# A change to a kernel

A Trainium2 kernel in raw Bass. Each change is traced through the code before it is run; then its result is given, and at the end why.

## The inputs

From the reference program:

~~~python
D_MODEL = 1024
BATCH = 1
SEQ = 256
DEPTH = 2
N_MIXERS = 2
N_EVEN = (DEPTH + 1) // 2
N_ODD = DEPTH // 2
NORM_EPS = 1e-6
RWKV_HEAD_DIM = 64
RWKV_HEADS = D_MODEL // RWKV_HEAD_DIM
LORA_DECAY = 64
LORA_AAA = 64
LORA_MV = 32
LORA_GATE = 160
LNX_EPS = 64e-5
N_SHIFT_MIX = 6
S5_GROUP = 16
S5_GROUPS = D_MODEL // S5_GROUP
S5_STATE = 64
S5_DT_MIN = 1e-3
S5_DT_MAX = 1e-1
S5_EIG_MAX = -1e-4
D_FF = 2816
N_EXPERTS = 8
TOP_K = 2
D_EXPERT = 3584
MOE_BLOCK = 256
kernel_name = 'rwkv7_s5_moe_hybrid'
~~~

The reference program's inputs, by name, type and shape:

~~~text
x: float32 [1, 256, 1024]
norm_mix: float32 [2, 1024]
norm_ffn: float32 [2, 1024]
final_norm: float32 [1024]
rwkv_mu: float32 [1, 6, 1024]
rwkv_w_rkv: float32 [1, 3, 1024, 1024]
rwkv_w0: float32 [1, 1024]
rwkv_w1: float32 [1, 1024, 64]
rwkv_w2: float32 [1, 64, 1024]
rwkv_a0: float32 [1, 1024]
rwkv_a1: float32 [1, 1024, 64]
rwkv_a2: float32 [1, 64, 1024]
rwkv_g1: float32 [1, 1024, 160]
rwkv_g2: float32 [1, 160, 1024]
rwkv_k_k: float32 [1, 1024]
rwkv_k_a: float32 [1, 1024]
rwkv_r_k: float32 [1, 16, 64]
rwkv_lnx_w: float32 [1, 1024]
rwkv_lnx_b: float32 [1, 1024]
rwkv_w_o: float32 [1, 1024, 1024]
rwkv_v0: float32 [0, 1024]
rwkv_v1: float32 [0, 1024, 32]
rwkv_v2: float32 [0, 32, 1024]
s5_lam_re: float32 [1, 64, 64]
s5_lam_im: float32 [1, 64, 64]
s5_log_step: float32 [1, 64]
s5_b_re: float32 [1, 64, 64, 16]
s5_b_im: float32 [1, 64, 64, 16]
s5_c_re: float32 [1, 64, 16, 64]
s5_c_im: float32 [1, 64, 16, 64]
s5_d: float32 [1, 1024]
s5_w_glu: float32 [1, 1024, 2048]
s5_b_glu: float32 [1, 2048]
ffn_gate: float32 [1, 1024, 2816]
ffn_up: float32 [1, 1024, 2816]
ffn_down: float32 [1, 2816, 1024]
moe_router: float32 [1, 1024, 8]
moe_gate: float32 [1, 8, 1024, 3584]
moe_up: float32 [1, 8, 1024, 3584]
moe_down: float32 [1, 8, 3584, 1024]
~~~

## The kernel

This version passes the check below. Parts that the changes do not touch are left out, as marked.

~~~python
from contextlib import ExitStack
import math
import numpy as np
import concourse.bass as bass
from concourse import mybir
F32 = mybir.dt.float32
I32 = mybir.dt.int32
U32 = mybir.dt.uint32
ALU = mybir.AluOpType
ACT = mybir.ActivationFunctionType
F32R = mybir.dt.float32r
AX_X = mybir.AxisListType.X
P = 128
D = 1024
T = 256
KC = D // P
HEADS, HD = 16, 64
FF, FE, NEXP = 2816, 3584, 8
STATES = 64
CH = 64
# ... lines 21 to 31 left out
STEP = 4
NQ = 4
CHUNKS = T // STEP
# ... lines 35 to 37 left out
STRIPS = SLOTS // 32
GROUPS = FM * STRIPS // 4
RA, RB = 7, 7
# ... lines 41 to 56 left out
def shape_constants():
# ... lines 58 to 60 left out
    own, u = s % CH, np.arange(CH)[None, :]
# ... lines 62 to 64 left out
    c[:, C_M2:C_M2 + CH] = own < u
    c[:, C_M2 + CH:C_M2 + 2 * CH] = own <= u
    c[:, C_EYE:C_EYE + CH] = own == u
    for l in range(LEVELS):
        b = 2 ** l
        c[:, C_LVL + l * CH:C_LVL + (l + 1) * CH] = (own // (2 * b) == u // (2 * b)) & (own // b % 2 == 0) & (u // b % 2 == 1)
# ... lines 71 to 79 left out
def build(nc, xT, prm_d, con_d, wsq, wffn, wglu, wmoe, lora1_d, lora2_d, s5p_d, s5b_d, s5c_d, rout_d, out_d):
    with ExitStack() as ctx:
# ... lines 82 to 89 left out
        def S(name):
            if name not in names:
                names[name] = ctx.enter_context(nc.semaphore(name))
            return names[name]
# ... lines 94 to 162 left out
        COS = at("COS", [P, 2 * NQ, T], F32, r(0))
        SIN = at("SIN", [P, 2 * NQ, T], F32, r(8))
# ... lines 165 to 167 left out
        CW = at("CW", [P, STEP + 1, 2, 32, 32], F32, r(16))
        BK2 = at("BK2", [P, 2, 32, 32], F32, r(56))
        BK = [CW[:, STEP], CW[:, 0], BK2[:, :, :, :]]
        MAG = at("MAG", [P, 2 * NQ, T], F32, r(16))
        BBT = [at(f"BBT{n}", [P, 2, KC, P], F32, r(o)) for n, o in enumerate((80, 104, 96, 56))]
        TAP = [at(f"TAP{n}", [P, 4, STEP, 32], F32, off=80 * 1024 + o * 4) for n, o in enumerate((C_RST, C_M2))]
        PQ = at("PQ", [P, NQ, 2, T], F32, 0)
# ... lines 175 to 180 left out
        HN = at("HN", [P, KC, T], F32, r(64))
# ... lines 182 to 193 left out
        S5T = at("S5T", [P, 21, 32], F32, off=r(112) * 1024 + 384)
# ... lines 195 to 218 left out
        PS = ctx.enter_context(nc.psum_tensor("PS", [P, 8, 512], F32))
        ident, ones = CON[:, C_ID:C_ID + P], CON[:, C_ONE:C_ONE + P]
        head_ones = CON[:, C_HEAD:C_HEAD + P]
        def prm(name, j=None):
            o = PARAMS.index(name) * KC
            if j is None:
                return PRM[:, o:o + KC].unsqueeze(2).to_broadcast([P, KC, T])
            return PRM[:, o + j:o + j + 1]
        def half(bank, h):
            return PS[:, bank, h * T:(h + 1) * T]
# ... lines 229 to 248 left out
        strip = lambda q: slice(32 * q, 32 * q + 32)
        ROUNDS = {4: (0, 0), 5: (0, 2), 6: (None, 0), 8: (1, 0), 9: (1, 2), 10: (2, 0), 11: (2, 2), 12: (3, 0), 13: (3, 2)}
        TURNED = (0, 6, 10, 14)
# ... lines 252 to 256 left out
        SPREAD_BANK = {0: 3, 1: 3, 2: 4, 4: 0}
# ... lines 258 to 261 left out
        def spread_scale(n, chunks):
            first = SPREAD_BANK[n]
            return PS[:, first:first + 4, 0:QT].unsqueeze(1).to_broadcast([P, chunks, 4, QT])
# ... lines 265 to 274 left out
        def _(sp):
# ... lines 276 to 278 left out
            def load(n, src):
                dest, landed, _ = item(n)
                sp.dma_start(dest[:, 0:src.shape[1]], src).then_inc(landed, 16)
# ... lines 282 to 303 left out
            sp.wait_ge(S("bu_ps"), 2 * NQ)
# ... lines 305 to 312 left out
            def load_block(b, ex, first=False):
                for p in range(NP + LAG):
                    if p < NP:
                        if p >= RA:
                            sp.wait_ge(S("m_gu"), pair_done(b, p - RA))
                        elif not first:
                            sp.wait_ge(S("m_gu"), pair_done(b - 1, p - RA + NP))
                        elif p >= 3:
                            sp.wait_ge(S("glu_used"), 2 * (p - 3) + 1)
                        load_a(b, p, ex)
                    if p >= LAG:
                        for i in (2 * (p - LAG), 2 * (p - LAG) + 1):
                            if not first or i >= RB:
                                sp.wait_ge(S("m_used"), b * FM + i - RB + 1)
                            elif i == RB - 1:
                                sp.wait_ge(S("glu_used"), NGLU)
                            load_b(b, i, ex)
            sp.wait_ge(S("yq_ps"), KC)
# ... lines 331 to 337 left out
            for g in range(NG):
                pair = slice(2 * g, 2 * g + 2)
                sp.wait_ge(S("n_out"), 24 + 2 * (g + 1))
                sp.dma_start(out_d[:, pair, :], HN[:, pair, :]).then_inc(S("out_sent"), 16)
            sp.wait_ge(S("out_sent"), 16 * NG)
        @block.scalar
        def _(act):
            def square(n, sq, chunks):
                act.activation(flat(sq[:, chunks, :]), flat(HT[:, chunks, :]), ACT.Square).then_inc(S("sq"), 1)
# ... lines 347 to 360 left out
            def project_out(m, part, dest):
                act.wait_ge(S("used"), 4 * m + part + 1)
                act.activation(flat(dest[:, 2 * part:2 * part + 2, :]), PS[:, part % 2, :], ACT.Copy)\
                   .then_inc(S("sq_out"), 1)
            def sigmoids(n):
                act.wait_ge(S("lora2_mm"), n + 1)
                for dest, name, bank in ((SG, "w0", 4), (AG, "a0", 6)):
                    for j in range(4 * n, 4 * n + 4):
                        act.activation(dest[:, j, :], half(bank + j % 4 // 2, j % 2), ACT.Sigmoid, bias=prm(name, j))\
# ... lines 370 to 379 left out
            def input_high(dest, src, ready):
                act.wait_ge(S("mixed"), ready)
                for h in halves:
                    act.activation(flat(dest[:, h, :]), flat(src[:, h, :]), ACT.Copy).then_inc(S("x_hi"), 1)
# ... lines 384 to 425 left out
            for g in range(NG):
                pair = slice(2 * g, 2 * g + 2)
                for n, dest in enumerate((VT, KT, BT)):
                    act.wait_ge(S("t_ps"), 4 * g + n + 1)
                    act.activation(dest[:, pair, :, :].rearrange("p a b c -> p (a b c)"), PS[:, 4 + n, :], ACT.Copy)\
# ... lines 431 to 492 left out
            for n in range(4):
                pair = slice(2 * n, 2 * n + 2)
                act.wait_ge(S("n_out"), 8 + 2 * (n + 1))
# ... lines 496 to 500 left out
            act.activation(S5T[:, 1, :], S5P[:, 2, :], ACT.Exp).then_inc(S("p_act"), 1)
            act.wait_ge(S("p_dve"), 1)
            act.activation(S5T[:, 4, :], S5T[:, 2, :], ACT.Tanh, scale=0.5).then_inc(S("p_act"), 1)
            act.wait_ge(S("p_dve"), 2)
            act.activation(S5T[:, 10, :], S5T[:, 8, :], ACT.Sin, scale=TWO_PI / 2).then_inc(S("p_act"), 1)
            act.activation(S5T[:, 13, :], S5T[:, 8, :], ACT.Sin, scale=TWO_PI).then_inc(S("p_act"), 1)
            def expand(dest, src, m, scale=1.0):
                for h in range(2):
                    own = slice(h * STATES, (h + 1) * STATES)
                    act.activation(dest[own, m, :, 16 * h:16 * h + 16], src[own, m, :, :], ACT.Copy, scale=scale)\
                       .then_inc(S("blk"), 1)
            def turned_back(k, n):
# ... lines 513 to 515 left out
                act.activation(flat(BBT[k][:, n // 2, n % 2 * 4:n % 2 * 4 + 4, :]), PS[:, 3, :], ACT.Copy).then_inc(S("bt_sb"), 1)
# ... lines 517 to 527 left out
            def between(t):
# ... lines 529 to 537 left out
                if t in (2, 7, 8, 10):
                    dest, src, ready = {2: (0, 1, 2), 7: (1, 2, 12), 8: (2, 1, 14), 10: (1, 2, 16)}[t]
# ... lines 540 to 542 left out
                    elif t == 10:
                        act.wait_ge(S("bt_ps"), TURNED[1] + 4)
                    for m in range(2):
                        expand(BK[dest], BD[src], m)
                if t == 9:
                    act.wait_ge(S("bb"), 10)
                    act.wait_ge(S("bt_ps"), 6)
                    expand(CW[:, STEP], CD[0], 0)
                    expand(CW[:, STEP], CD[0], 1, -1.0)
                if t in (16, 20):
                    n = (16, 20).index(t)
                    part = slice(NQ * n, NQ * n + NQ)
                    act.wait_ge(S("table"), NQ * (n + 1))
                    for x in (SIN, COS):
                        act.activation(flat(x[:, part, :]), flat(x[:, part, :]), ACT.Sin, scale=TWO_PI).then_inc(S("trig"), 1)
# ... lines 558 to 577 left out
            for c in range(0, KC, 2):
                act.wait_ge(S("yq_ps"), c + 2)
                act.activation(flat(HN[:, c:c + 2, :]), PS[:, c // 2, :], ACT.Gelu_apprx_tanh).then_inc(S("s_y"), 1)
# ... lines 581 to 604 left out
            def out_high(blocks):
                act.wait_ge(S("m_used"), blocks * FM)
                act.activation(OH[:, 0:768], flat(PS[:, 2:4, :])[0:SLOTS, 0:768], ACT.Copy, scale=GSL[:, 0:1]).then_inc(S("o_hi"), 1)
                for n in range(STRIPS):
                    act.activation(OQ[strip(n), :], flat(PS[:, 2:4, :])[96:128, n * 256:(n + 1) * 256], ACT.Copy).then_inc(S("o_q"), 1)
                act.wait_ge(S("o_q"), blocks * STRIPS)
                act.activation(OH[:, 768:D], OQ[:, :], ACT.Copy, scale=GSL[:, 0:1]).then_inc(S("o_hi"), 1)
            def steps(b, first, last):
                for g in range(GROUPS):
# ... lines 614 to 617 left out
                    if g == 1 and not first:
# ... lines 619 to 642 left out
        def _(pe):
            def keep_busy(count, bank, square=ident):
                for n in range(count):
                    pe.matmul(PS[:, bank, 0:P], square, square, start=True, stop=True)
            def norm_part(n, sq, part, start, stop, per=1):
                pe.wait_ge(S("sq"), (0, 2, 6, 10, 17)[n] + part + 1)
                one = ONE0[:, :] if n == 0 else ones
                for k in range(part * per, part * per + per):
                    for q in range(4):
                        mm = pe.matmul(PS[32 * q:32 * q + 32, SUM_BANK[n], 0:QT], one[:, 0:32], sq[:, k, q * QT:(q + 1) * QT],
                                       start=start and k == 0, stop=stop and k == KC - 1, skip_group_check=True)
# ... lines 654 to 701 left out
            def lora_out(n):
                for j in range(4 * n, 4 * n + 4):
                    for rows, bank in ((slice(0, 64), 4), (slice(64, 128), 6)):
                        mm = pe.matmul(half(bank + j % 4 // 2, j % 2), LORA2[rows, 0, j * P:(j + 1) * P], TL[rows, :],
# ... lines 706 to 709 left out
            for k in range(KC):
                pe.wait_ge(S("mixed"), k + 1)
                for part in range(2):
                    for h in range(2):
                        mm = pe.matmul(half(part, h), item(part)[0][:, h * D + k * P:h * D + (k + 1) * P], XK[:, k, :],
                                       start=k == 0 and h == 0, stop=k == KC - 1, skip_group_check=True)
# ... lines 716 to 721 left out
            for k in range(KC):
                for x, cols in ((XW, slice(0, 64)), (XA, slice(64, 128))):
                    mm = pe.matmul(PS[cols, 2, 0:T], LORA1[:, k, cols], x[:, k, :], start=k == 0, stop=k == KC - 1,
                                   skip_group_check=True)
# ... lines 726 to 735 left out
            def head_sums(src, bank, done):
                for j in range(KC):
                    mm = pe.matmul(half(bank + j // 2, j % 2), head_ones, src[:, j, :], start=True, stop=True)
                mm.then_inc(S(done), 1)
            quarter = lambda n: slice(32 * n, 32 * n + 32)
            def head_sum(j, src, bank):
                cols = slice(C_HSEL + 32 * (j % 2), C_HSEL + 32 * (j % 2) + 32)
                return pe.matmul(PS[quarter(j // 2), bank, 0:T], CON[:, cols], src[:, j, :], start=j % 2 == 0, stop=j % 2 == 1,
                                 skip_group_check=True)
            def spread(j, bank):
                cols = slice(C_SPR + P * (j % 2), C_SPR + P * (j % 2) + P)
                return pe.matmul(half(bank, j % 2), CON[quarter(j // 2), cols], NV[quarter(j // 2), :], start=True, stop=True)
# ... lines 748 to 791 left out
                            cols = (2 * jj + c2) * P
                            tr = pe.transpose(PS[:, 4 + n, cols:cols + P], src[:, 2 * g + jj, c2 * P:(c2 + 1) * P], ident)
                    tr.then_inc(S("t_ps"), 1)
                if g > 0:
                    pe.wait_ge(S("t_sb"), 4 * (g - 1) + 4)
                for jj in range(2):
                    for c2 in range(2):
                        cols = (2 * jj + c2) * P
                        tr = pe.transpose(PS[:, 7, cols:cols + P], flat(AR[:, 2 * g + jj, c2, 0, :, :]), ident)
                tr.then_inc(S("t_ps"), 1)
            def from_keys(g):
                if g >= 2:
                    pe.wait_ge(S("pv_sb"), g - 1)
                for jj, c2, hh in units:
                    n = unit_of(jj, 2 * c2, hh)
                    for odd in range(2):
                        mm = pe.matmul(PS[rows[1 - odd], g % 2, n * CH:(n + 1) * CH], MK[rows[odd], 0, g, n, :],
# ... lines 809 to 818 stand in the diff
                                       ident[rows[odd], rows[odd]], start=True, stop=True)
                mm.then_inc(S("x_ps"), 1)
            def left(l, g):
                m = 4 * (l - 1) + g
                pe.wait_ge(S("lt"), 4 * l + g + 1)
                pe.wait_ge(S("x_sb"), 4 * (l - 1) + g + 1)
                if m >= 2:
                    pe.wait_ge(S("y_sb"), m - 1)
                for n in range(8):
                    for odd in range(2):
                        mm = pe.matmul(PS[rows[1 - odd], m % 2, n * CH:(n + 1) * CH], LT[l % 2][rows[odd], g, n, :],
                                       XI[rows[odd], g, n, :], start=True, stop=True)
                mm.then_inc(S("y_ps"), 1)
            def both(l, g):
                n0 = 4 * l + g
                bank = 2 + 2 * (n0 % 2)
                pe.wait_ge(S("y_sb"), 4 * (l - 1) + g + 1)
                pe.wait_ge(S("z_sb"), z_done(n0 - 2))
                if l < LEVELS - 1:
                    pe.wait_ge(S("x_sb"), n0 - 1)
                for n in range(8):
                    for odd in range(2):
                        other = rows[1 - odd]
                        y, z = YS[other, g, n, :], ZI[other, g, n, :]
                        if l < LEVELS - 1:
                            mx = pe.matmul(PS[rows[odd], bank, n * CH:(n + 1) * CH], z, y, start=True, stop=True)
                        mz = pe.matmul(PS[other, bank + 1, n * CH:(n + 1) * CH], y, z, start=True, stop=True)
# ... lines 846 to 860 left out
            def into_states(g):
# ... lines 862 to 866 left out
                for c in range(3):
                    tok, c2 = rows[c % 2], c // 2
                    for jj in range(2):
                        for hh in range(2):
                            j, n, hc = 2 * g + jj, unit_of(jj, c, hh), slice(hh * HD, (hh + 1) * HD)
                            out = PS[rows[hh], 5 + c, j * CH:(j + 1) * CH]
                            pe.matmul(out, BT[tok, j, c2, hc], ug[tok, g % 2, n, 0, :], start=j == 0, stop=False,
                                      skip_group_check=True)
                            mm = pe.matmul(out, KT[tok, j, c2, hc], VT[tok, j, c2, hc], start=False, stop=True,
                                           skip_group_check=True)
# ... lines 877 to 881 left out
                for jj in range(2):
                    for c in (1, 2, 3):
                        for hh in range(2):
                            j, n, tok, bank = 2 * g + jj, unit_of(jj, c, hh), rows[c % 2], 2 + (c + 1) % 2
                            if c < 3:
                                pe.matmul(PS[rows[hh], bank, jj * CH:(jj + 1) * CH], ug[tok, g % 2, n, 1, :],
                                          BT[tok, j, c // 2, hh * HD:(hh + 1) * HD], start=True, stop=True)
                            cols = P + (jj if c == 2 else 2 * jj + c // 2) * CH
                            mm = pe.matmul(PS[rows[hh], bank, cols:cols + CH], ug[tok, g % 2, n, 1, :], MB[tok, 1, g, n, :],
                                           start=True, stop=True)
                mm.then_inc(S("g_ps"), 1)
            def chain_state(c):
# ... lines 894 to 896 left out
                for j in range(KC):
                    for hh in range(2):
                        mm = pe.matmul(PS[rows[hh], 5 + c, j * CH:(j + 1) * CH], GB[rows[hh], c - 1, j, :], SS[rows[hh], c - 1, j, :],
                                       start=False, stop=True, skip_group_check=True)
                mm.then_inc(S("c_ps"), 1)
            def own_outputs(g, odd):
                if odd:
                    pe.wait_ge(S("own"), g + 1)
                elif g == 0:
                    pe.wait_ge(S("x_sb"), 4 * (LEVELS - 1))
                elif g == 1:
                    pe.wait_ge(S("ug_act"), NG)
                elif g == 2:
# ... lines 910 to 913 left out
                for jj in range(2):
                    for c2 in range(2):
                        for hh in range(2):
# ... lines 917 to 919 left out
                            pe.matmul(out, VT[tok, j, c2, hc], MK[tok, 1, g, n, :], start=jj == 0 and c == 0, stop=False,
                                      skip_group_check=True)
                            mm = pe.matmul(out, PA[g // 2][tok, g % 2, n, 0, :], MB[tok, 1, g, n, :], start=False, stop=c == 0,
                                           skip_group_check=True)
                mm.then_inc(S("own_odd" if odd else "own"), 1)
# ... lines 925 to 935 left out
            def outputs_of_state(c):
# ... lines 937 to 939 left out
                for g in range(NG):
                    for jj in range(2):
                        for hh in range(2):
                            j = 2 * g + jj
                            out = PS[rows[hh], Y_BANK[g], jj * T + c * CH:jj * T + (c + 1) * CH]
                            mm = pe.matmul(out, SS[rows[hh], c - 1, j, :], RGS[rows[hh], j, RG_AT[c], :], start=False, stop=True,
                                           skip_group_check=True)
# ... lines 947 to 1011 left out
            for k in range(KC):
                if k % 2 == 0:
                    pe.wait_ge(S("yg"), k // 2 + 1)
                for h in range(2):
                    mm = pe.matmul(half(W_BANK[0], h), w[:, h * D + k * P:h * D + (k + 1) * P], T1[:, k, :],
                                   start=k == 0 and h == 0, stop=k == KC - 1, skip_group_check=True)
# ... lines 1018 to 1034 left out
            def three(out, w, first, xh, xl, k_count, start, stop):
                mm = None
                for k in range(k_count):
                    cols = slice(first + k * P, first + (k + 1) * P)
                    wh, wl = WHI[:, w, cols], WLO[:, w, cols]
                    for n, (a, b) in enumerate(((wh, xh(k)), (wh, xl(k)), (wl, xh(k)))):
                        mm = pe.matmul(out, a, b, start=start and k == 0 and n == 0,
                                       stop=stop and k == k_count - 1 and n == 2, skip_group_check=True)
# ... lines 1043 to 1067 left out
            def turn_round(k, n):
                done = TURNED[k] + n
                pe.wait_ge(S("blk"), (8, 24, 28, 36)[k])
                if done > 0:
                    pe.wait_ge(S("bt_sb"), done)
                for c in range(4):
                    first = 4 * (n % 2 * 4 + c)
                    tr = pe.transpose(PS[:, 3, c * P:(c + 1) * P], flat(BK[(0, 1, 2, 1)[k]][:, n // 2, first:first + 4, :]), ident)
                tr.then_inc(S("bt_ps"), 1)
            def tap_round(n):
                pe.wait_ge(S("blk"), 20)
                pe.wait_ge(S("bt_sb"), 4 + n)
                for c in range(4):
                    for m in range(2):
                        for q in range(NQ):
                            j = 4 * (4 * n + c) + q
                            mm = pe.matmul(PS[32 * q:32 * q + 32, 3, c * P:(c + 1) * P], BK[0][:, m, j, :], CW[:, 0:STEP, m, j, :],
                                           start=m == 0, stop=m == 1, skip_group_check=True)
                mm.then_inc(S("bt_ps"), 1)
            def prepare(t, x):
                if t in ROUNDS:
                    k, n = ROUNDS[t]
                    if k is None:
                        tap_round(n + x)
                    else:
                        turn_round(k, n + x)
            for t in range(NFFN):
                ffn_gate_up(t)
                prepare(t, 0)
                if t >= 1:
                    ffn_down(t - 1)
                prepare(t, 1)
            ffn_down(NFFN - 1)
            for g in range(NG):
                norm_part(2, SQ2, g, g == 0, g == NG - 1, 2)
                keep_busy((0, 1, 1, 7)[g], 1)
# ... lines 1104 to 1126 stand in the diff
                            pe.matmul(out[:, :, d:STEP], TAP[c // 4][strip(q), c % 4, d, :],
# ... lines 1128 to 1142 stand in the diff
                for h in range(2):
                    for k in chunks:
                        if t == 0 and h == 0:
                            pe.wait_ge(S("s_y"), k // 2 + 1)
                        mm = pe.matmul(half(4 + t % 4, h), GLUW[:, t, h * D + k * P:h * D + (k + 1) * P], HN[:, k, :],
                                       start=first and h == 0 and k == chunks[0], stop=k == KC - 1, skip_group_check=True)
                return mm
            def route_part(k):
                if k == 0:
                    pe.wait_ge(S("rout_in"), 16)
                pe.wait_ge(S("hg"), k + 1)
                for b in range(2):
                    mm = pe.matmul(PS[:, 0, 8 * b:8 * b + 8], HG[:, k, b * P:(b + 1) * P], ROUT[:, k, :],
                                   start=k == 0 and b == 0, stop=k == KC - 1, skip_group_check=True)
                return mm
            def square_part(k):
                if k < KC - 1:
                    pe.wait_ge(S("sq"), 10 + k + 1)
                else:
                    pe.wait_ge(S("hg"), NGLU + 1)
                for b in range(2):
                    mm = pe.matmul(PS[:, 3, b:b + 1], SQG[:, k, b * P:(b + 1) * P], ones[:, 0:1],
                                   start=k == 0 and b == 0, stop=k == KC - 1, skip_group_check=True)
# ... lines 1166 to 1173 stand in the diff
            read_out(0)
            for t in range(4):
                pe.wait_ge(*glu_in(t))
                pe.wait_ge(S("s_lin"), NQ + t + 1)
                glu_part(t, range(0, 4), True)
            read_out(1)
            for t in range(NGLU):
                if t < 4:
                    mm = glu_part(t, range(4, 8), False)
                else:
                    pe.wait_ge(*glu_in(t))
                    pe.wait_ge(S("g_mul"), t - 3)
                    mm = glu_part(t, range(8), True)
                mm.then_inc(S("glu_used"), 1)
                if t > 0:
                    route_part(t - 1)
                    square_part(t - 1)
            def turn_tokens(b, chunks):
                for k in chunks:
# ... lines 1193 to 1203 left out
            pe.matmul(PS[:, 7, 0:16].rearrange("p (b e) -> p b e", b=2), cum, RT[:, :, 5, 0:8], start=True, stop=True,
                      skip_group_check=True)
            pe.matmul(PS[:, 7, 8:16], ones, m0, start=False, stop=True, skip_group_check=True).then_inc(S("logits"), 1)
            pe.matmul(PS[:, 0, 32:40], ones, m0, start=True, stop=False)
            pe.matmul(PS[:, 0, 32:40], ones, m1, start=False, stop=True).then_inc(S("logits"), 1)
            def gate_up(b, g):
# ... lines 1210 to 1212 left out
                for k in range(KC):
                    for a in range(4):
                        e, s = divmod(4 * r + a, STRIPS)
                        mm = pe.matmul(PS[strip(a), GU_BANK[r], 0:T], XGT[:, k, strip(s)],
                                       EXA[(2 * quad + e // 2) % RA][:, e % 2, k * T:(k + 1) * T], start=k == 0, stop=k == KC - 1,
                                       tile_position=(0, 32 * a), skip_group_check=True)
                mm.then_inc(S("m_gu"), 1)
            def down_region(i, r, start, stop):
                for a in range(4):
                    quarter, s = (r, a) if a < STRIPS else (STRIPS, r)
                    mm = pe.matmul(PS[strip(a), 2 + r // 2, r % 2 * 256:(r % 2 + 1) * 256],
                                   MHT[:, i % RB * SLOTS + 32 * s:i % RB * SLOTS + 32 * s + 32],
                                   EXB[i % RB][:, quarter * 256:(quarter + 1) * 256], start=start and r != 1, stop=stop,
                                   tile_position=(0, 32 * a), skip_group_check=True)
# ... lines 1227 to 1237 left out
            def gather(b):
                pe.wait_ge(S("sel"), 3 * b + 2)
                for k in range(KC):
                    for n in range(2):
                        for a in range(4):
                            first = k * P + 32 * a
                            mm = pe.matmul(PS[strip(a), 5 + k // 4, k % 4 * SLOTS:(k % 4 + 1) * SLOTS], XTOK[:, n, first:first + 32],
                                           SEL[:, n, :], start=n == 0, stop=n == 1, tile_position=(0, 32 * a), skip_group_check=True)
                mm.then_inc(S("xg_ps"), 1)
            def slots_back(b):
# ... lines 1248 to 1250 left out
                for n in range(2):
                    mm = pe.matmul(PS[0:SLOTS, 7, T:T + 1], SEL[:, n, :], GCOL[:, n, :], start=n == 0, stop=n == 1,
                                   skip_group_check=True)
# ... lines 1254 to 1262 left out
            def block(b, first, last):
                pe.wait_ge(S("xg_act"), 1 if first else b + 1)
                for g in range(GROUPS):
                    gate_up(b, g)
                    if g >= 2:
                        if g == 2 and not first:
# ... lines 1269 to 1271 left out
                        if g == 3 and not first:
                            scatter(b, 1)
                    elif not first:
# ... lines 1275 to 1279 left out
                    if g == GROUPS - 4 and not last:
                        if not first:
# ... lines 1282 to 1318 left out
        def _(dve):
# ... lines 1320 to 1339 left out
            for g in range(NG):
                pair = slice(2 * g, 2 * g + 2)
                dve.wait_ge(S("x_gain"), 2 * g + 2)
                tt(by_quarter(HNP[:, pair, 1:T + 1]), by_quarter(HNP[:, pair, 1:T + 1]), spread_scale(0, 2), ALU.mult)\
                    .then_inc(S("n_out"), 2)
                dve.wait_ge(S("n_out"), 2 * g + 2)
# ... lines 1346 to 1350 left out
            def mix(m, dest):
                for j in range(KC):
                    stt(dest[:, j, :], XX[:, j, :], prm(f"mu{m}", j), HNP[:, j, 1:T + 1], ALU.mult, ALU.add)\
# ... lines 1354 to 1362 left out
            def gated(g):
# ... lines 1364 to 1367 left out
                tt(GG[:, pair, :], gate, gain.unsqueeze(2).to_broadcast([P, 2, T]), ALU.mult).then_inc(S("gated"), 1)
# ... lines 1369 to 1381 left out
            def input_low(dest, src, high, first):
                for n, h in enumerate(halves):
                    dve.wait_ge(S("x_hi"), first + n + 1)
                    tt(flat(dest[:, h, :]), flat(src[:, h, :]), flat(high[:, h, :]).bitcast(F32), ALU.subtract)\
# ... lines 1386 to 1426 left out
            for g in range(NG):
                pair = slice(2 * g, 2 * g + 2)
                tokens = lambda x: x[:, pair, :].rearrange(by_chunk, t=CH)
                own = lambda x, odd: x[:, pair, :].rearrange("p u (c e t) -> p u c e t", e=2, t=CH)[:, :, :, odd, :]
                last = WC[:, pair, :].rearrange("p u c -> p (u c)").unsqueeze(2).to_broadcast([P, 8, CH])
# ... lines 1432 to 1434 left out
                for odd in range(2):
                    stt(AR[:, pair, :, 0, 1 - odd, :], own(KK, odd), -1.0, own(SG, odd), ALU.mult, ALU.mult).then_inc(S("hat_part"), 1)
                    tt(AR[:, pair, :, 1, 1 - odd, :], own(RR, odd), own(WD, odd), ALU.mult).then_inc(S("hat_part"), 1)
# ... lines 1438 to 1442 left out
            dve.wait_ge(S("kk_ps"), 3)
            for g in range(NG):
                pair = slice(2 * g, 2 * g + 2)
                dve.wait_ge(S("sq_out"), 9 + g)
                tt(flat(T3[:, pair, :]), PS[:, 4 + g, :], flat(VV[:, pair, :]), ALU.mult).then_inc(S("kk"), 1)
            causal = CON[:, C_M2:C_M2 + 2 * CH].rearrange("p (k t) -> p k t", k=2).unsqueeze(1).to_broadcast([P, 4, 2, CH])
            eye = CON[:, C_EYE:C_EYE + CH].unsqueeze(1).to_broadcast([P, 8, CH])
            eights = lambda bank: PS[:, bank, :].rearrange("p (a b) -> p a b", b=CH)
            dve.wait_ge(S("used"), 12)
            for g in range(NG):
                for n, dest in enumerate((MB, MK)):
                    dve.wait_ge(S("m_ps"), 2 * g + n + 1)
                    for hh in range(2):
                        tt(dest[:, :, g, hh::2, :].rearrange("p k u t -> p u k t"),
                           PS[:, 2 * n + hh, :].rearrange("p (u k t) -> p u k t", u=4, k=2), causal, ALU.mult).then_inc(S("m_sb"), 1)
            dve.wait_ge(S("kk"), 8)
# ... lines 1459 to 1465 stand in the diff
                        own, other = slice(odd * CH, odd * CH + CH), slice(CH - odd * CH, P - odd * CH)
                        tt(ZI[other, g], eye[own], LT[0][own, g], ALU.add).then_inc(S("z_sb"), 1)
                if l < LEVELS - 1:
                    dve.wait_ge(S("x_ps"), n0 + 1)
                    tt(XI[:, g], eye if l == 0 else XI[:, g], eights(bank), ALU.add).then_inc(S("x_sb"), 1)
                if l > 0:
                    dve.wait_ge(S("z_ps"), n0 - 3)
                    dve.wait_ge(S("z_sb"), z_done(n0 - 4))
                    tt(ZI[:, g], ZI[:, g], eights(bank + 1), ALU.add).then_inc(S("z_sb"), 1)
                if n0 in (9, 13, 17, 21):
                    gated((n0 - 9) // 4)
            dve.wait_ge(S("dw"), 2)
            for g in range(NG):
                pair = slice(2 * g, 2 * g + 2)
                dve.wait_ge(S("ug_ps"), g + 1)
                dve.tensor_copy(PA[g // 2][:, g % 2, 4:8, :, :].rearrange("p a b c -> p (a b c)"), PS[:, 1, :]).then_inc(S("ug_dve"), 1)
# ... lines 1482 to 1549 left out
            for g in range(NG):
                pair = slice(2 * g, 2 * g + 2)
                dve.wait_ge(S("x_gain"), 8 + 2 * g + 2)
                tt(by_quarter(HNF[:, pair, :]), by_quarter(HNF[:, pair, :]), spread_scale(1, 2), ALU.mult).then_inc(S("n_out"), 2)
# ... lines 1554 to 1558 left out
            q = lambda n: S5T[:, n, :]
# ... lines 1560 to 1590 left out
                link(tt(q(9), q(9), q(17), ALU.add))
                link(tt(q(9), q(9), q(16), ALU.mult))
                link(tt(q(15), q(15), q(0), ALU.mult))
                link(tt(q(14), q(14), lam_im, ALU.mult))
                link(tt(q(15), q(15), q(14), ALU.subtract))
                link(tt(q(15), q(15), q(16), ALU.mult))
            coef = lambda n: S5T[:, n, :].unsqueeze(2).to_broadcast([P, 32, 16])
            tok = CON[:, C_TOK + STEP - 1:C_TOK + T:STEP]
            made = [0]
            def complex_by(dest, src, c_re, c_im):
                u, w = BCT
                for m, op in ((0, ALU.subtract), (1, ALU.add)):
                    if made[0] > 0:
                        dve.wait_ge(S("bb"), made[0])
                    made[0] += 1
                    tt(u[:, :, :], src[:, m], coef(c_re), ALU.mult)
                    link(tt(w[:, :, :], src[:, 1 - m], coef(c_im), ALU.mult))
# ... lines 1608 to 1614 stand in the diff
                link(ts(cos, cos, MAGIC, None, ALU.subtract))
                for own, j in tiles:
                    stt(SIN[:, n, own], tok, S5T[:, 8, j:j + 1], COS[:, n, own], ALU.mult, ALU.subtract).then_inc(S("t_sin"), 1)
                dve.wait_ge(S("t_sin"), 4 * n + 4)
                link(ts(cos, sin, 0.25, MAGIC, ALU.add, ALU.add))
                link(ts(cos, cos, MAGIC, 0.25, ALU.subtract, ALU.subtract))
                tt(cos, sin, cos, ALU.subtract).then_inc(S("table"), 1)
                dve.wait_ge(S("table"), n + 1)
            def prepare(t):
                if t == 0:
                    parameters()
                elif t == 1:
                    dve.wait_ge(S("b_in"), 32)
                    complex_by(BD[1], BD[0], 9, 15)
                elif t < 6:
                    if t == 2:
                        dve.wait_ge(S("c_in"), 32)
                    elif t == 5:
                        dve.wait_ge(S("blk"), 4)
                        link(tt(E32[:, :], CON[:, C_EYE:C_EYE + 32], CON[:, C_EYE + 32:C_EYE + 64], ALU.add))
                        o = PARAMS.index("s5_d") * KC
                        link(tt(DD[:, :, :], E32[:, :].unsqueeze(1).to_broadcast([P, KC, 32]),
                                PRM[:, o:o + KC].unsqueeze(2).to_broadcast([P, KC, 32]), ALU.mult))
                    dve.wait_ge(S("bb"), 2 * t - 2)
                    complex_by(CD[(t - 1) % 4], CD[t - 2], 18, 19)
                elif t < 9:
                    if t > 6:
                        dve.wait_ge(S("blk"), (8, 24)[t - 7])
                    dve.wait_ge(S("bb"), 2 * t - 2)
                    complex_by(BD[1 + (t - 5) % 2], BD[1 + t % 2], 18, 19)
                elif t == 9:
                    dve.wait_ge(S("bt_sb"), 6)
                    for n in range(2):
                        tt(TAP[n][:, :, 0, :], TAP[n][:, :, 0, :], DD[:, 4 * n:4 * n + 4, :], ALU.add).then_inc(S("taps"), 1)
                elif 11 <= t < 19:
                    dve.wait_ge(S("blk"), 36)
                    table(t - 11)
# ... lines 1652 to 1659 stand in the diff
            for t in range(NFFN):
                dve.wait_ge(S("f_silu"), t + 1)
                tt(FHF[:, t % 2, :], FSG[:, t % 2, :], half(t % 3, 1), ALU.mult).then_inc(S("f_mul"), 1)
                if t + 2 < NFFN:
                    ffn_lo_a(t + 2, 0)
                dve.wait_ge(S("f_hh"), t + 1)
                tt(FHL[:, t % 2, :], FHF[:, t % 2, :], FHH[:, t % 2, :].bitcast(F32), ALU.subtract).then_inc(S("f_hl"), 1)
                if t + 2 < NFFN:
                    ffn_lo_a(t + 2, 1)
                if t + 1 < NFFN:
                    ffn_lo_b(t + 1)
                prepare(t)
            for g in range(NG):
                pair = slice(2 * g, 2 * g + 2)
                if g < NG - 1:
                    dve.wait_ge(S("f_ps"), NFFN + g + 1)
                else:
                    dve.wait_ge(S("used"), NSQ + NFFN)
                tt(flat(HT[:, pair, :]), flat(HT[:, pair, :]), PS[:, 4 + g, :], ALU.add).then_inc(S("h_out"), 1)
            dve.wait_ge(S("h_out"), 8)
            scale_of_tokens(2)
            for j in range(KC):
                one = slice(j, j + 1)
                stt(by_quarter(HN[:, one, :])[:, 0], by_quarter(HT[:, one, :])[:, 0], prm("mix1", j), spread_scale(2, 1)[:, 0], ALU.mult, ALU.mult)\
                    .then_inc(S("n_out"), 1)
            def turn_by(n):
                v = n % 2
# ... lines 1687 to 1695 stand in the diff
                dve.wait_ge(S("s_ab"), n + 1)
                tt(SA[:, v, 0, :], SA[:, v, 0, :], SB_[:, v, 1, :], ALU.add).then_inc(S("s_rot"), 1)
                tt(SA[:, v, 1, :], SA[:, v, 1, :], SB_[:, v, 0, :], ALU.subtract).then_inc(S("s_rot"), 1)
            def scan(n):
                v = n % 2
                dve.wait_ge(S("s_rot"), 2 * n + 2)
                if n >= 2:
                    dve.wait_ge(S("s_prod"), 4 * n - 6)
                for m in range(2):
                    dve.tensor_tensor_scan(SGS[:, v, m, :], MAG[:, n, :], SA[:, v, m, :], 0.0, ALU.mult, ALU.add).then_inc(S("s_g"), 1)
            dve.wait_ge(S("mag"), 2)
            dve.wait_ge(S("trig"), 4)
            turn_by(0)
            rotate(0)
            for n in range(2 * NQ):
                if n < 2 * NQ - 1:
                    turn_by(n + 1)
                scan(n)
                if n < 2 * NQ - 1:
# ... lines 1715 to 1724 left out
            wide = lambda n, c=0: RT[:, :, n, c:c + 1].to_broadcast([P, 2, 8])
            iota8 = CON[:, C_E8:C_E8 + 8].unsqueeze(1).to_broadcast([P, 2, 8])
# ... lines 1727 to 1770 left out
            def blocks_in_order():
                wide_row = lambda x: x.rearrange("p a b -> p (a b)")
                experts = CON[0:1, C_E8:C_E8 + 8].unsqueeze(1).to_broadcast([1, 2, 8])
# ... lines 1774 to 1788 left out
            def product(b, g):
# ... lines 1790 to 1794 left out
                for a in range(4):
                    first = (4 * g + a) % (RB * STRIPS) * 32
                    for q in range(4):
                        tr = dve.transpose(MHT[strip(q), first:first + 32], MHF[strip(a), strip(q)])
                tr.then_inc(S("m_ht"), 1)
            def last_quarter(n):
                dve.tensor_copy(OQ[strip(n), :], flat(PS[:, 2:4, :])[96:128, n * 256:(n + 1) * 256]).then_inc(S("o_q"), 1)
# ... lines 1802 to 1811 left out
            def steps(b, first, last):
                for g in range(GROUPS):
                    product(b, g)
                    if g == 1 and not first:
                        out_low(b)
                    if g in (2, 3) and not first:
# ... lines 1818 to 1827 left out
                    if g == 9 and first:
# ... lines 1829 to 1851 left out
            for n, h in enumerate(halves):
                dve.wait_ge(S("scat_ps"), 2 * last_block + 3 + n)
                bank = (5, 0)[n]
                tt(flat(HT[:, h, :]), flat(HT[:, h, :]), flat(PS[:, bank:bank + 2, :]), ALU.add).then_inc(S("h_moe"), 1)
            scale_of_tokens(4)
            for g in range(NG):
                pair = slice(2 * g, 2 * g + 2)
                dve.wait_ge(S("end_g"), g // 2 + 1)
                tt(by_quarter(HN[:, pair, :]), by_quarter(HN[:, pair, :]), spread_scale(4, 2), ALU.mult).then_inc(S("n_out"), 2)
        @block.gpsimd
        def _(pool):
            tt = pool.tensor_tensor
            pool.wait_ge(S("tables_in"), 16)
            eye = CON[:, C_EYE:C_EYE + CH].unsqueeze(1).to_broadcast([P, KC, CH])
            pool.wait_ge(S("hat"), NG)
            pool.wait_ge(S("used"), 12)
            for c in range(2):
                tt(DW[:, c], eye, WC[:, :, c + 1].unsqueeze(2).to_broadcast([P, KC, CH]), ALU.mult).then_inc(S("dw"), 1)
            for l in range(LEVELS):
                mask = CON[:, C_LVL + l * CH:C_LVL + (l + 1) * CH].unsqueeze(1).to_broadcast([P, 8, CH])
                for g in range(NG):
# ... lines 1873 to 1875 left out
                    elif l == 2:
                        pool.wait_ge(S("x_ps"), g + 1)
                        pool.wait_ge(S("z_sb"), z_done(g))
                    elif l > 2:
                        pool.wait_ge(S("y_ps"), 4 * (l - 3) + g + 1)
                    tt(LT[l % 2][:, g], MB[:, 0, g], mask, ALU.mult).then_inc(S("lt"), 1)
            pool.wait_ge(S("yg"), 4)
            pool.dma_start(S5P[:, :, :], s5p_d).then_inc(S("s5_in"), 16)
            for m in range(2):
                pool.dma_start(BD[0][:, m].rearrange("p a b -> p (a b)"), s5b_d[m]).then_inc(S("b_in"), 16)
            for m in range(2):
                pool.dma_start(CD[0][:, m].rearrange("p a b -> p (a b)"), s5c_d[m]).then_inc(S("c_in"), 16)
            pool.wait_ge(S("used"), NSQ)
            pool.memset(CW[:, :, :, :, :].rearrange("p a b c d -> p (a b c d)"), 0.0).then_inc(S("zero"), 1)
            pool.memset(BK2[:, :, :, :].rearrange("p a b c -> p (a b c)"), 0.0).then_inc(S("zero"), 1)
            pool.wait_ge(S("trig"), 4)
            pool.wait_ge(S("used"), NSQ + NFFN)
            for n in range(2 * NQ):
                v, q = n % 2, n % NQ
                pool.wait_ge(S("s_g"), 2 * n + 2)
                if n > 0:
                    pool.wait_ge(S("s_prod"), 4 * n)
# ... lines 1898 to 1904 stand in the diff
            gain = PARAMS.index("final") * KC
            pool.wait_ge(S("meta"), 1)
            last_block = pool.value_load(META[0:1, 0:1], min_val=NEXP - 1, max_val=NEXP - 1 + MORE)
            for n, h in enumerate(halves):
                pool.wait_ge(S("h_moe"), 2 * last_block + n + 3)
                of_half = PRM[:, gain + 4 * n:gain + 4 * n + 4].unsqueeze(2).to_broadcast([P, KC // 2, T])
                tt(HN[:, h, :], HT[:, h, :], of_half, ALU.mult).then_inc(S("end_g"), 1)
def kernel(**inputs):
    import concourse.bacc as bacc
    from concourse.bass_utils import run_bass_kernel_spmd
    g = {k: np.asarray(v) for k, v in inputs.items()}
    col = lambda v: v.reshape(KC, P).T
    vectors = [g["norm_mix"][0], g["norm_mix"][1], g["norm_ffn"][0], g["norm_ffn"][1], g["final_norm"],
               *g["rwkv_mu"][0], g["rwkv_w0"][0], g["rwkv_a0"][0], g["rwkv_k_k"][0], g["rwkv_k_a"][0],
               g["rwkv_r_k"][0].reshape(D), g["rwkv_lnx_w"][0], g["rwkv_lnx_b"][0], g["s5_d"][0],
               g["s5_b_glu"][0][:D], g["s5_b_glu"][0][D:]]
    def columns(w):
# ... lines 1922 to 1961 left out
~~~

## The check

Each version is built for the chip and then run in the instruction-level simulator with its race detector on. The run must end, and the outputs must be finite and agree with the reference within bounds. A version can fail by a data race, a semaphore race, a deadlock, NaN or inf, wrong values, a read of memory that it has not written, or a refusal by the build. The simulator fills memory that was never written with NaN and refuses most reads of bytes that still belong to an earlier tile.

## Change 1, to the kernel above

~~~diff
--- before.py
+++ after.py
@@ -809,10 +809,8 @@
                                        VT[rows[odd], 2 * g + jj, c2, hh * HD:(hh + 1) * HD], start=True, stop=True)
                 mm.then_inc(S("pv_ps"), 1)
             def first_level(g):
-                bank = 2 + 2 * (g % 2)
+                bank = 2 + g
                 pe.wait_ge(S("lt"), g + 1)
-                if g >= 2:
-                    pe.wait_ge(S("x_sb"), g - 1)
                 for n in range(8):
                     for odd in range(2):
                         mm = pe.matmul(PS[rows[odd], bank, n * CH:(n + 1) * CH], LT[0][rows[odd], g, n, :],
@@ -1104,23 +1102,32 @@
             spread_rows(2)
             keep_busy(3, 1)
             by_step = lambda x: x.rearrange("p (n i) -> p n i", i=STEP)
-            def drive(part):
-                for cc in range(4):
-                    c = 4 * part + cc
-                    if part == 0 or cc == 0:
-                        pe.wait_ge(S("n_out"), 16 + (c + 1 if part == 0 else KC))
+            def drive_chunk(c):
+                pe.wait_ge(S("n_out"), 16 + (KC if c == 1 else c + 1))
+                if c >= 2:
+                    pe.wait_ge(S("s_lin"), c if c == 3 else 1)
+                for m in range(2):
+                    for i in range(STEP):
+                        for q in range(NQ):
+                            mm = pe.matmul(PS[:, 4 * (c == 1) + q, m * CHUNKS:(m + 1) * CHUNKS], BBT[STEP - 1 - i][strip(q), m, c, :],
+                                           by_step(HN[strip(q), c, :])[:, :, i], start=i == 0, stop=i == STEP - 1,
+                                           tile_position=(32 * q, 0), skip_group_check=True)
+                mm.then_inc(S("bu_ps"), 1)
+            def drive_quads(chunks):
+                pe.wait_ge(S("s_lin"), 2)
+                for c in chunks:
                     for m in range(2):
                         for i in range(STEP):
                             for q in range(NQ):
-                                first = m * T + cc * CHUNKS
-                                mm = pe.matmul(PS[:, 4 * part + q, first:first + CHUNKS], BBT[STEP - 1 - i][strip(q), m, c, :],
+                                first = m * T + (c - 4) * CHUNKS
+                                mm = pe.matmul(PS[:, 4 + q, first:first + CHUNKS], BBT[STEP - 1 - i][strip(q), m, c, :],
                                                by_step(HN[strip(q), c, :])[:, :, i], start=i == 0, stop=i == STEP - 1,
                                                tile_position=(32 * q, 0), skip_group_check=True)
-                                if cc == 3 and m == 1 and i == STEP - 1:
+                                if c == KC - 1 and m == 1 and i == STEP - 1:
                                     mm.then_inc(S("bu_ps"), 1)
             def taps(part):
+                pe.wait_ge(S("s_lin"), NQ)
                 for c in range(4 * part, 4 * part + 4):
-                    pe.wait_ge(S("s_lin"), c // 2 + 1)
                     for d in range(STEP):
                         for q in range(NQ):
                             out = by_step(PS[strip(q), c // 2, c % 2 * T:(c % 2 + 1) * T])
@@ -1128,15 +1135,19 @@
                                       by_step(HN[strip(q), c, :])[:, :, 0:STEP - d], start=c % 2 == 0 and d == 0, stop=False,
                                       tile_position=(32 * q, 32 * q), skip_group_check=True)
             def read_out(part):
-                pe.wait_ge(S("s_prod"), 16 * (part + 1))
                 for cc in range(4):
                     c = 4 * part + cc
+                    if part == 0:
+                        pe.wait_ge(S("s_prod"), 4 * (c + 1))
+                    elif cc == 0:
+                        pe.wait_ge(S("s_prod"), 8 * NQ)
                     for i in range(STEP):
                         for m in range(2):
                             for q in range(NQ):
                                 out = by_step(PS[strip(q), c // 2, c % 2 * T:(c % 2 + 1) * T])
+                                slot, first = (cc, q * CHUNKS) if part == 0 else (q, cc * CHUNKS)
                                 mm = pe.matmul(out[:, 1:CHUNKS, i], CW[:, i + 1, m, 4 * c + q, :],
-                                               PQ[:, q, m, cc * CHUNKS:(cc + 1) * CHUNKS - 1], start=False,
+                                               PQ[:, slot, m, first:first + CHUNKS - 1], start=False,
                                                stop=i == STEP - 1 and m == 1, skip_group_check=True)
                     mm.then_inc(S("yq_ps"), 1)
             def glu_part(t, chunks, first):
@@ -1166,8 +1177,12 @@
                 return mm
             pe.wait_ge(S("bt_sb"), 18)
             pe.wait_ge(S("n_var"), SUMMED[2])
-            drive(0)
-            drive(1)
+            drive_chunk(0)
+            drive_chunk(1)
+            drive_chunk(2)
+            drive_quads((4, 5))
+            drive_chunk(3)
+            drive_quads((6, 7))
             pe.wait_ge(S("taps"), 2)
             taps(0)
             taps(1)
@@ -1459,7 +1474,7 @@
             link(tt(T3[:, :, :], T3[:, :, :], prm("ln_b"), ALU.add))
             for n0 in range(4 * LEVELS):
                 l, g = n0 // 4, n0 % 4
-                bank = 2 + 2 * (n0 % 2)
+                bank = 2 + g if l == 0 else 2 + 2 * (n0 % 2)
                 if l == 0:
                     dve.wait_ge(S("lt"), n0 + 1)
                     for odd in range(2):
@@ -1608,7 +1623,7 @@
                     tt(dest[:, m], u[:, :, :], w[:, :, :], op).then_inc(S("bb"), 1)
             def table(n):
                 sin, cos = SIN[:, n, :], COS[:, n, :]
-                tiles = [(slice(cc * CHUNKS, (cc + 1) * CHUNKS), 16 * (n // NQ) + 4 * cc + n % NQ) for cc in range(4)]
+                tiles = [(slice(cc * CHUNKS, (cc + 1) * CHUNKS), 4 * n + cc if n < NQ else 16 + 4 * cc + n - NQ) for cc in range(4)]
                 for own, j in tiles:
                     ts(COS[:, n, own], tok, S5T[:, 8, j:j + 1], MAGIC, ALU.mult, ALU.add).then_inc(S("t_round"), 1)
                 dve.wait_ge(S("t_round"), 4 * n + 4)
@@ -1652,8 +1667,8 @@
                 elif t == 19:
                     dve.wait_ge(S("bt_ps"), 18)
                     for part in range(2):
-                        own = MAG[:, NQ * part:NQ * part + NQ, :].rearrange("p q (c n) -> p q c n", c=4)
-                        mag = S5T[:, 20, 16 * part:16 * part + 16].rearrange("p (c q) -> p q c", q=NQ)
+                        own = MAG[:, NQ * part:NQ * part + NQ, :].rearrange("p u (b n) -> p u b n", b=4)
+                        mag = S5T[:, 20, 16 * part:16 * part + 16].rearrange("p (c q) -> p c q" if part == 0 else "p (c q) -> p q c", q=NQ)
                         link(dve.tensor_copy(own, mag.unsqueeze(3).to_broadcast([P, NQ, 4, CHUNKS])))
                         dve.memset(own[:, :, :, 0], 0.0).then_inc(S("mag"), 1)
             ffn_lo_b(0)
@@ -1687,9 +1702,16 @@
                 dve.wait_ge(S("bu_ps"), n + 1)
                 if n >= 2:
                     dve.wait_ge(S("s_g"), 2 * n - 2)
-                bu = PS[:, n, :].rearrange("p (a t) -> p a t", a=2)
                 for x, trig, done in ((SA, COS, "s_ab"), (SB_, SIN, "s_lin")):
-                    tt(x[:, v, :, :], bu, trig[:, n:n + 1, :].to_broadcast([P, 2, T]), ALU.mult).then_inc(S(done), 1)
+                    if n < NQ:
+                        first = 4 if n == 1 else 0
+                        bu = PS[:, first:first + NQ, 0:2 * CHUNKS].rearrange("p q (m t) -> p m q t", m=2)
+                        dest = x[:, v, :, :].rearrange("p m (q t) -> p m q t", q=NQ)
+                        angle = trig[:, n, :].rearrange("p (q t) -> p q t", q=NQ).unsqueeze(1).to_broadcast([P, 2, NQ, CHUNKS])
+                    else:
+                        bu, dest = PS[:, n, :].rearrange("p (a t) -> p a t", a=2), x[:, v, :, :]
+                        angle = trig[:, n:n + 1, :].to_broadcast([P, 2, T])
+                    tt(dest, bu, angle, ALU.mult).then_inc(S(done), 1)
             def rotate(n):
                 v = n % 2
                 dve.wait_ge(S("s_lin"), n + 1)
@@ -1898,7 +1920,7 @@
                 for x, trig in ((SPC, COS), (SPS, SIN)):
                     tt(x[:, :, :], SGS[:, v, :, :], trig[:, n:n + 1, :].to_broadcast([P, 2, T]), ALU.mult).then_inc(S("s_prod"), 1)
                 if n >= NQ:
-                    pool.wait_ge(S("yq_ps"), 4)
+                    pool.wait_ge(S("yq_ps"), n - NQ + 1)
                 pool.wait_ge(S("s_prod"), 4 * n + 2)
                 tt(PQ[:, q, 0, :], SPC[:, 0, :], SPS[:, 1, :], ALU.subtract).then_inc(S("s_prod"), 1)
                 tt(PQ[:, q, 1, :], SPS[:, 0, :], SPC[:, 1, :], ALU.add).then_inc(S("s_prod"), 1)
~~~

### Trace

1. Hunks in order, no judgement.
- `first_level`: bank `2 + g` (2 to 5) replaces 2, 4, 2, 4; the `x_sb` wait goes.
- `drive` becomes `drive_chunk` (banks 0-3, or 4-7 for c=1, columns 0:128) and `drive_quads` (banks 4-7), with new `n_out` and `s_lin` waits.
- `taps`: one wait `s_lin >= 4`.
- `read_out`: a per-chunk `s_prod` wait and a new PQ slot and column.
- Call order: chunks 0, 1, 2, quads (4,5), chunk 3, quads (6,7).
- DVE level 0: bank `2 + g`.
- `table`: new column index j for n < 4.
- MAG: a new layout for part 0.
- `turn_by`: four-bank reads for n < 4.
- Pool: `yq_ps >= n - NQ + 1` in place of 4.

2. `first_level` against its reader. For g = 0..3 PE writes banks 2, 3, 4, 5, each followed by `x_ps`. DVE at n0 = g waits `x_ps >= n0+1` and reads `eights(2 + g)`. The removed `x_sb >= g-1` guarded reuse of banks 2 and 4 inside level 0, and no bank repeats there now.

3. Could `both(1, g)` overwrite an unread level-0 bank? `both(1,0)` has n0=4, writes banks 2 and 3, and waits `x_sb >= 3`; DVE's reads of those banks are increments 1 and 2. `both(1,1)` writes banks 4 and 5 behind `x_sb >= 4`; those reads are increments 3 and 4. `both(1,2)` and `both(1,3)` wait for 5 and 6. `left` writes only banks 0 and 1. The level boundary is ordered.

4. Could banks 3 and 5 still hold earlier work when level 0 reaches them? Bank 3 is read for MK (`PS[:, 2*n + hh]`, n=1, hh=1), and bank 5 by ACT's `PS[:, 4 + n, :]` copies. The version before already wrote bank 2 (MK, hh=0) and bank 4 (VT copies) in the same phase. The call sites of `first_level` and the waits ahead of `lt` are left out, so whether they cover bank 3's last `m_sb` and bank 5's last `t_sb` is not visible. This stays a reservation, not a finding.

5. Layout of part 0. Slot n now means chunk c=n and block q of 64 columns means strip q. `table` gives j = 4n+cc with cc the block: n=0 gives 0,1,2,3 and n=3 gives 12 to 15. The S5 state index is 4c+q, as in `CW[:, i+1, m, 4*c+q, :]`. For n=5 it gives 16+4cc+1, the same as before. MAG for part 0 uses `p c q`, so u=c and b=q match; part 1 keeps `p q c`. The memset zeroes each block's first column, so the scan restarts at each strip.

6. `drive_chunk` values. For c, q, m, PE writes `PS[:, bank, m*64:(m+1)*64]` over four i. `start=i==0` clears the bank's bits: the Trainium skill says that `first_mm` clears bits over the whole bank and quadrants but leaves data. At m=1 the m=0 sum is finished, so its data survives. For one q the bank is fixed, so the four row tiles go to four different banks. That matters because two row tiles of one tiling mode that write the same bank and quadrant collide when nothing orders them.

7. `turn_by` shapes. `PS[:, first:first+4, 0:128]` becomes [128, 2, 4, 64] with steps 64, 512, 1; dest splits 256 into 4x64; angle broadcasts [128, 1, 4, 64] to two m. Every column read was written by the eight (q, m) groups. One PSUM input and one SBUF input meet the VectorE rule of at most one tensor from PSUM. Three free dimensions also occur in the passing mask multiply (`p u k t`).

8. Do the first drives overwrite `spread_scale(2)` in banks 4-7, which DVE reads for `n_out`? Chunk 0 goes to banks 0-3 behind `n_out >= 17`. Chunk 1 goes to banks 4-7 and waits 16+8=24, after all eight scalings. Later chunks inherit that on the same queue.

9. WAR on the reused banks.
- Chunk 2, banks 0-3: `s_lin >= 1`, the second of turn 0's two reads; VectorE is strict FIFO.
- Quads (4,5), banks 4-7: `s_lin >= 2`, turn 1's reads.
- Chunk 3, banks 0-3: `s_lin >= 3`, turn 2's reads.
- Quads (6,7): they use columns 128:256 and 384:512, and no reader is in banks 4-7 until `bu_ps >= 5`.
- Taps, banks 0-3: `s_lin >= 4`, turn 3's reads.
- GLU, banks 4-7: `s_lin >= 5 + t`, after turn 4+t.

10. `bu_ps` count. Chunks 0 to 3 add one each, in that order; the increment sits on the last matmul, and MATMULs complete in program order. Quads (4,5) add none. c=7, m=1, i=3 adds four, one per bank 4 to 7. Total 8, so SP's `bu_ps >= 2*NQ` still means that every drive has finished with BBT. Turn n waits n+1: turn 4 waits 5, which bank 4's last matmul posts.

11. Does the interleaving deadlock? PE at chunk 3 needs turn 2: `bu_ps >= 3` is posted, and `s_g >= 2` comes from scan(0), which needs rotate(0). Taps need turn 3: `bu_ps >= 4`, `s_g >= 4`, from scans 0 and 1. Scan 2 needs `s_prod >= 2` from Pool n=0, which needs only `s_g >= 2` and its earlier gates. Nothing there waits for taps.

12. `read_out` and PQ. Pool stores slot n into `PQ[:, n % 4]`, four `s_prod` increments per n. For part 0, chunk c reads slot c, columns q*64 to q*64+62, behind `s_prod >= 4(c+1)`: c=0 waits 4, c=3 waits 16. Part 1 waits 32 once and reads slot q, columns cc*64 onward, the unchanged layout.

13. PQ reuse. Pool n=4 overwrites slot 0 after `yq_ps >= 1`, when chunk 0's readers are done; n=7 waits 4 for slot 3. Chunk 0 itself waits only for `s_prod >= 4`, so there is no cycle. Scan 6 waits `s_prod >= 18`, Pool n=4's products, which precede its `yq_ps` wait. Later GLU waits reach `s_lin >= 8`; turn 7 needs `s_g >= 12`, scan 5, with `s_prod >= 14`.

14. Gelu and PSUM. ACT waits `yq_ps >= c+2` and reads bank c//2; both chunks of that bank are complete, and PE has moved to the next. Gelu overwrites HN, whose drive and tap readers precede `read_out` in PE order.

15. Weighing. No fault appears in the printed lines. The riskiest new access is `drive_chunk(3)` rewriting banks 0-3 between the two quad passes; `pe.wait_ge(S("s_lin"), c if c == 3 else 1)` closes it. The earlier entry into banks 3 and 5 rests on hidden waits; a failure there would be a data race. The forecast is a pass.

Verdict before the run: it passes the check (chance of passing: 83 in 100).

### Result

The version passed the check. It also gave the right result on a Trainium2 chip.

## Why change 1 passed

A near version failed with a data race:

~~~text
PsumBankConflict: PSUM bank conflict (core 0): DVE READ(PS) and the earlier PE WRITE(PS) both use PSUM bank 0, partitions 0-31, and nothing orders them: the earlier instruction is PE instruction #4261 and engine DVE is only synchronized with PE instructions through #4252.
Prior Instruction I-7439 :  PE Matmult out=[dt.float32@PS_set+128:[[4096, 128], [1, 64]]] in=[dt.float32@HN_145_set+258:[[2048, 32], [4, 64]], dt.float32@BBT1_133_set+128:[[2048, 32], [1, 128]]] start_tensor_calc=False stop_tensor_calc=False tile_size=(32, 128) tile_position=(0, 0) 
[cut]
~~~

From that version to this one:

~~~diff
--- before.py
+++ after.py
@@ -1103,17 +1103,26 @@
             keep_busy(3, 1)
             by_step = lambda x: x.rearrange("p (n i) -> p n i", i=STEP)
-            def drive(part):
-                for cc in range(4):
-                    c = 4 * part + cc
-                    if part == 0 or cc == 0:
-                        pe.wait_ge(S("n_out"), 16 + (c + 1 if part == 0 else KC))
+            def drive_chunk(c):
+                pe.wait_ge(S("n_out"), 16 + (KC if c == 1 else c + 1))
+                if c >= 2:
+                    pe.wait_ge(S("s_lin"), c if c == 3 else 1)
+                for m in range(2):
+                    for i in range(STEP):
+                        for q in range(NQ):
+                            mm = pe.matmul(PS[:, 4 * (c == 1) + q, m * CHUNKS:(m + 1) * CHUNKS], BBT[STEP - 1 - i][strip(q), m, c, :],
+                                           by_step(HN[strip(q), c, :])[:, :, i], start=i == 0, stop=i == STEP - 1,
+                                           tile_position=(32 * q, 0), skip_group_check=True)
+                mm.then_inc(S("bu_ps"), 1)
+            def drive_quads(chunks):
+                pe.wait_ge(S("s_lin"), 2)
+                for c in chunks:
                     for m in range(2):
                         for i in range(STEP):
                             for q in range(NQ):
-                                first = cc * 2 * CHUNKS + m * CHUNKS if part == 0 else m * T + cc * CHUNKS
-                                mm = pe.matmul(PS[:, 4 * part + q, first:first + CHUNKS], BBT[STEP - 1 - i][strip(q), m, c, :],
+                                first = m * T + (c - 4) * CHUNKS
+                                mm = pe.matmul(PS[:, 4 + q, first:first + CHUNKS], BBT[STEP - 1 - i][strip(q), m, c, :],
                                                by_step(HN[strip(q), c, :])[:, :, i], start=i == 0, stop=i == STEP - 1,
                                                tile_position=(32 * q, 0), skip_group_check=True)
-                                if m == 1 and i == STEP - 1 and (q == NQ - 1 if part == 0 else cc == 3):
+                                if c == KC - 1 and m == 1 and i == STEP - 1:
                                     mm.then_inc(S("bu_ps"), 1)
             def taps(part):
@@ -1169,6 +1178,10 @@
             pe.wait_ge(S("bt_sb"), 18)
             pe.wait_ge(S("n_var"), SUMMED[2])
-            drive(0)
-            drive(1)
+            drive_chunk(0)
+            drive_chunk(1)
+            drive_chunk(2)
+            drive_quads((4, 5))
+            drive_chunk(3)
+            drive_quads((6, 7))
             pe.wait_ge(S("taps"), 2)
             taps(0)
@@ -1692,5 +1705,6 @@
                 for x, trig, done in ((SA, COS, "s_ab"), (SB_, SIN, "s_lin")):
                     if n < NQ:
-                        bu = PS[:, 0:NQ, 2 * CHUNKS * n:2 * CHUNKS * (n + 1)].rearrange("p q (m t) -> p m q t", m=2)
+                        first = 4 if n == 1 else 0
+                        bu = PS[:, first:first + NQ, 0:2 * CHUNKS].rearrange("p q (m t) -> p m q t", m=2)
                         dest = x[:, v, :, :].rearrange("p m (q t) -> p m q t", q=NQ)
                         angle = trig[:, n, :].rearrange("p (q t) -> p q t", q=NQ).unsqueeze(1).to_broadcast([P, 2, NQ, CHUNKS])
~~~

Turns 0 to 3 now each read four banks after a single chunk, so VectorE can be reading a bank while PE drives a later chunk. The Trainium skill's PSUM page states the deciding rule: two engines must be ordered per bank and 32-partition quadrant, whatever the columns.

The near version put every part-0 chunk in banks 0-3 at columns `cc * 2 * CHUNKS` and posted `bu_ps` after each chunk. Its message names a PE write at PS element 128 with `BBT1` and HN offset 258. That is chunk 1, m=0, i=2, q=0, the ninth matmul of the chunk, so #4252 fits chunk 0's last matmul, which posts the first `bu_ps`. The DVE read is likely turn 0's read of bank 0; the columns differ, the bank does not.

Here chunk 1 goes to banks 4-7 through `4 * (c == 1) + q`, and `turn_by` follows with `first = 4 if n == 1 else 0`. Each return to a bank set waits: chunk 2 and chunk 3 by `pe.wait_ge(S("s_lin"), c if c == 3 else 1)`, the quads by `pe.wait_ge(S("s_lin"), 2)`. The kernel before posted `bu_ps` for part 0 only at `cc == 3`, when PE had finished that bank's drives, and each turn read one bank.

The trace in hindsight. The forecast was right. Step 9 decided it: it pairs each PE return to banks 0-3 or 4-7 with the turn whose reads must be finished, and step 10 confirms that each `bu_ps` value is posted by the chunk or bank that the turn reads. Step 4 rested on left-out lines: the waits ahead of `first_level` that order the earlier use of banks 3 and 5. The pass shows that no race was reported there, and the chip gave the right result; which hidden line orders it is still not printed.

To carry over. When a PSUM result is handed over in smaller pieces, check that the producer's next matmuls go to other banks or wait for the reader; disjoint columns of one bank in the same quadrant do not separate two engines.
